# A change to a kernel

A Trainium2 kernel in Tile. Each change is traced through the code before it is run; then its result is given, and at the end why.

## The inputs

From the reference program:

~~~python
D_MODEL = 1024
BATCH = 1
SEQ = 256
DEPTH = 2
HEAD_DIM = 64
D_MIX = D_MODEL
N_HEADS_A = 4
N_HEADS_B = 4
N_HEADS_C = D_MIX // HEAD_DIM - N_HEADS_A - N_HEADS_B
ROPE_DIM = HEAD_DIM // 4
ROPE_THETA = 500000.0
MOBA_BLOCK = 256
MOBA_TOPK = 3
DSA_TOPK = 256
IDX_HEADS = 8
IDX_DIM = 64
Q_BLOCK = 128
D_FF = 2816
N_MOD = 9
RMS_EPS = 1e-6
NEG = -1e30
SPLIT_SIZES = (N_HEADS_A * HEAD_DIM, N_HEADS_A * HEAD_DIM, N_HEADS_A * HEAD_DIM,
               N_HEADS_B * HEAD_DIM, N_HEADS_B * HEAD_DIM, N_HEADS_B * HEAD_DIM,
               IDX_HEADS * IDX_DIM, IDX_DIM, IDX_HEADS,
               N_HEADS_C * HEAD_DIM, N_HEADS_C * HEAD_DIM, N_HEADS_C * HEAD_DIM)
D_IN = sum(SPLIT_SIZES)
DEPTH_2 = 4
N_MIXERS = 3
N_A = (DEPTH_2 + 2) // 3
N_B = (DEPTH_2 + 1) // 3
N_C = DEPTH_2 // 3
EPS = 1e-6
CONV_W = 4
N_MEM = 256
M_D_INNER = 2 * D_MODEL
M_HEAD_DIM = 64
M_HEADS = M_D_INNER // M_HEAD_DIM
M_GROUPS = 8
M_STATE = 128
M_IN = M_D_INNER + M_CONV_DIM + M_HEADS
def setup_inputs(seed=0):
    out = dict(first_inputs(seed))
    for name, value in second_inputs(seed + 1).items():
        if name != "x":
            out[name + "_2"] = value
    return out
def setup_inputs(seed=0):
    import zlib
    import numpy as np
    out = dict(_drawn_inputs(seed))
    spreads = {}
    factors = {'qk_g': 8.0,
     'out_g': 3.321,
     'ln_xattn_2': 8.0,
     'ln_mem_2': 8.0,
     'ln_ffn_2': 2.743,
     'm_conv_b_2': 6.522,
     'm_d_2': 4.96,
     'm_norm_w_2': 3.453,
     'h_lower_bounds_2': 8.0,
     'h_norm_w_2': 7.475,
     'g_a_log_2': 2.693,
     'g_norm_w_2': 8.0,
     'f_conv_b_2': 8.0}
    for name, (base, spread) in spreads.items():
        noise = np.random.default_rng([zlib.crc32(name.encode()), seed]).standard_normal(out[name].shape)
        drawn = base * np.exp(spread * noise) if base else spread * noise
        out[name] = __import__('jax').numpy.asarray(drawn.astype(out[name].dtype))
    for name, factor in factors.items():
        out[name] = (out[name] * factor).astype(out[name].dtype)
    return out
~~~

## The kernel

This version passes the check below. Parts that the changes do not touch are left out, as marked.

~~~python
from contextlib import ExitStack, contextmanager
import numpy as np
import concourse.bass as bass
import concourse.tile as tile
from concourse import mybir
F32 = mybir.dt.float32
F32R = mybir.dt.float32r
BF16 = mybir.dt.bfloat16
AF = mybir.ActivationFunctionType
OP = mybir.AluOpType
AX = mybir.AxisListType
PSUM = bass.MemoryType.PSUM
P = 128
T = 256
D = 1024
KC = D // P
FF = 2816
# ... lines 18 to 20 left out
BIG = -1e30
# ... lines 22 to 141 left out
class Normed:
    def __init__(self, net, e, sums, cols=False, out=None):
        self.net, self.e, self.sums, self.cols, self.out, self.r, self.then = net, e, sums, cols, out, None, None
    def finish(self):
        self.r = self.net.rstd(self.sums, self.cols, self.out)
        if self.then is not None:
            self.then()
class Net:
# ... lines 150 to 156 left out
        self.hp = pool("act", 1)
        self.tp = None
        self.ps = pool("ps", 2, space=PSUM)
        self.dp = pool("dram", 1, space=bass.MemoryType.DRAM)
        self.side = []
        self.pieces, self.share, self.first, self.r0 = 2, 0, False, None
# ... lines 163 to 168 left out
        before = self.tp
# ... lines 170 to 173 left out
    def name(self, s):
        self.n += 1
        return f"{s}{self.n}"
    def t(self, shape, tag, dtype=F32, bufs=None, pool=None):
        pool = pool or self.tp
        k = {} if bufs is None else {"bufs": bufs}
        return pool.tile(list(shape), dtype, tag=tag, name=self.name(tag), **k)
    def bank(self, tag, bufs):
        return self.ps.tile([P, 512], F32, tag=tag, name=self.name(tag), bufs=bufs)
    def acc_bank(self):
        return self.bank("acc", 4)
    def up_bank(self):
        return self.bank("up", 2)
    def ms_bank(self):
        return self.bank("ms", 2)
    def col(self, name, k=0, w=1):
        o = COFF[name] + k
        return self.cols[:, o : o + w]
    def split(self, src, hi, lo, engine=None):
        a = self.nc.scalar.activation(hi, src, AF.Copy)
        return a, (engine or self.nc.vector).tensor_tensor(lo, src, hi.bitcast(F32), op=OP.subtract)
    def slab(self, src, n=2048):
# ... lines 196 to 211 left out
    def up_slab(self, src):
        h, l = self.slab(src)
        return h.rearrange("p (k n) -> p k n", k=KC), l.rearrange("p (k n) -> p k n", k=KC)
    def down_slab(self, src):
        h, l = self.slab(src)
        return h.rearrange("p (k n) -> p k n", k=2), l.rearrange("p (k n) -> p k n", k=2)
    def mm(self, out, lhsT, rhs, start, stop):
        self.link(self.nc.tensor.matmul(out, lhsT=lhsT, rhs=rhs, start=start, stop=stop, skip_group_check=True))
# ... lines 220 to 224 left out
    def chained(self):
        before, self.chain = self.chain, True
        yield
        self.chain = before
# ... lines 229 to 232 left out
    def transpose(self, out, src, n=P):
        self.link(self.nc.tensor.transpose(out, src, self.ident[:n, :n]))
    def rsqrt(self, out, src, scale):
        self.act(out, src, AF.Ln, bias=self.eps, scale=scale)
        self.act(out, out, AF.Exp, scale=-0.5)
# ... lines 238 to 240 left out
        nc.vector.tensor_scalar(v, src, scale, EPS, op0=OP.mult, op1=OP.add)
# ... lines 242 to 252 left out
    def act(self, out, src, func, **k):
        name = "silu_and_others" if func == AF.Silu else "natural_log_exp_and_others"
        if name != self.table:
            self.loaded = self.nc.scalar.preload_act_table_set(name)
            for ins in self.used:
                self.after(self.loaded, ins)
            self.table, self.used = name, []
        self.used.append(self.after(self.nc.scalar.activation(out, src, func, **k), self.loaded))
    def silu(self, out, src, bias=0.0):
        self.act(out, src, AF.Silu, bias=bias)
# ... lines 263 to 277 left out
    def start_consts(self):
        nc, c = self.nc, self.cp
        self.ones = c.tile([P, P], F32, name="ones")
# ... lines 281 to 305 left out
        nc.vector.tensor_tensor(t, self.upper, self.ident, op=OP.subtract)
        nc.vector.tensor_scalar(self.causb, t, BIG, None, op0=OP.mult)
# ... lines 308 to 310 left out
        nc.vector.tensor_scalar(self.strictb, t, BIG, None, op0=OP.mult)
# ... lines 312 to 327 left out
        self.pieces = 2
# ... lines 329 to 390 left out
    def rstd(self, parts, cols=False, r=None):
        n = T + 2 if cols else T
        ss = self.ms_bank()[:, :n]
# ... lines 394 to 402 left out
    def parts_of(self, x, gain, eh, el, sums=True):
# ... lines 404 to 445 left out
    def scale(self, out, ps, r):
        n = out.shape[1]
        self.nc.vector.tensor_tensor(
            out, ps.rearrange("p (b t) -> p b t", b=n), r[:, :T].unsqueeze(1).to_broadcast([P, n, T]), op=OP.mult
        )
    def project(self, src, n, tag, bufs=2, bank=None):
        w = self.up_slab(src)
        ps = (bank or self.up_bank)()
        self.up_pair([ps[:, :T], ps[:, T:]], w, n)
        y = self.t([P, 2, T], tag, bufs=bufs)
        self.scale(y, ps, n.r)
        return y
    def accs(self):
        b = [self.acc_bank() for _ in range(4)]
        return [b[n // 2][:, (n % 2) * T : (n % 2 + 1) * T] for n in range(8)]
    def down_step(self, acc, w, j, g, first, last, banks=range(4)):
        for n in [2 * b + k for b in banks for k in range(2)]:
            c = slice(n * P, (n + 1) * P)
            self.mm3(acc[n], (w[0][:, j, c], w[1][:, j, c]), g, first and n % 2 == 0, last)
    def down_pair(self, acc, w, g, first, last):
        for banks in [range(b, b + 1) for b in range(4)] if last else [range(4)]:
            for j in range(2):
                self.down_step(acc, w, j, g(j), first and j == 0, last and j == 1, banks)
    def up_block(self, out, w, j, h, first, last=True):
        c = slice(j * P, (j + 1) * P)
        for k in range(KC):
            self.mm3(out, (w[0][:, k, c], w[1][:, k, c]), (h[0][:, k], h[1][:, k]), first and k == 0, last and k == KC - 1)
    def up_pair(self, out, w, n):
        if n.r is not None:
            for j in range(2):
                self.up_block(out[j], w, j, n.e, j == 0 or out[0].shape[-1] > T)
            return
        for high in (True, False):
            for k in range(KC):
                for j in range(2):
                    c = slice(j * P, (j + 1) * P)
                    if high:
                        self.mm(out[j], w[0][:, k, c], n.e[0][:, k], k == 0 and (j == 0 or out[0].shape[-1] > T), False)
                        self.mm(out[j], w[1][:, k, c], n.e[0][:, k], False, False)
                    else:
                        self.mm(out[j], w[0][:, k, c], n.e[1][:, k], False, k == KC - 1)
                if not high and k == 3:
                    with self.chained():
                        n.finish()
# ... lines 490 to 494 left out
    def residual(self, acc, gate=None):
        for n in range(8):
            if gate is None:
                self.nc.vector.tensor_tensor(self.x[:, n], acc[n], self.x[:, n], op=OP.add)
            else:
                self.nc.vector.scalar_tensor_tensor(
                    self.x[:, n], acc[n], gate[:, n : n + 1], self.x[:, n], op0=OP.mult, op1=OP.add
                )
    def glu(self, part, down, side):
        ns = FF // 256
# ... lines 505 to 508 left out
        for s in range(ns):
# ... lines 510 to 513 left out
            if s == 0:
                acc = self.accs()
# ... lines 516 to 521 left out
    def swiglu(self, l, i):
# ... lines 523 to 525 left out
        def part(s, g):
            s1 = self.t([P, 2, T], "s1")
            if s == 0:
                ps = [self.acc_bank() for _ in range(4)]
                for k, x in enumerate((w1, w3)):
                    w = self.up_slab(x[0])
                    self.up_pair([b[:, : T + 2] for b in ps[2 * k : 2 * k + 2]], w, e)
                self.early_done()
                y = self.t([P, 4, T], "gsc", bufs=1)
                c = self.t([P, 4], "gsh", bufs=1)
                for j in range(4):
                    self.scale(y[:, j : j + 1], ps[j][:, :T], e.r)
                    nc.vector.tensor_copy(c[:, j : j + 1], ps[j][:, T : T + 1])
                for j in range(2):
                    self.silu(s1[:, j], y[:, j], c[:, j : j + 1])
                    nc.vector.scalar_tensor_tensor(
                        g[:, j], y[:, 2 + j], c[:, 2 + j : 3 + j], s1[:, j], op0=OP.add, op1=OP.mult
                    )
                return
            ps = []
            for x in (w1, w3):
                w = self.up_slab(x[s])
                ps.append(self.up_bank())
                self.up_block(ps[-1][:, :T], w, 0, h, True)
                self.up_block(ps[-1][:, T:], w, 1, h, False)
            ps = [x.rearrange("p (b t) -> p b t", b=2) for x in ps]
            self.silu(s1, ps[0])
            nc.vector.tensor_tensor(g, ps[1], s1, op=OP.mult)
        acc = self.glu(part, a["w2"][l, i], lambda s: self.run_side(1 + s % 2))
# ... lines 555 to 558 left out
        ps = [self.up_bank()[:, :n] for _ in range(2)]
# ... lines 560 to 570 left out
    def rotate(self, q, t=None):
# ... lines 572 to 576 left out
        bc = lambda a, b: ro[:, :, a:b].unsqueeze(2).to_broadcast([P, z, n, b - a])
# ... lines 578 to 584 left out
        ps = self.up_bank()
        self.proj_pair(ps, self.up_slab(self.a["wtok"][l, n]), h)
        self.nc.scalar.activation(out, ps.rearrange("p (t n) -> p t n", t=2), AF.Copy)
    def qk_heads(self, l, n, k, h, dst):
# ... lines 589 to 591 left out
        sq = self.t([P, 2, T], "qsq", bufs=1)
        nc.gpsimd.tensor_tensor(sq, q, q, op=OP.mult)
        ss = self.t([P, 8], "qss")
# ... lines 595 to 599 left out
        nc.vector.tensor_tensor(q8, q8, r.unsqueeze(2).to_broadcast([P, 8, 64]), op=OP.mult)
# ... lines 601 to 608 left out
    def indexer(self, l, h):
# ... lines 610 to 613 left out
        for part in range(2):
# ... lines 615 to 637 left out
        for j in range(8):
# ... lines 639 to 644 left out
            for t, s in enumerate((slice(0, 128), slice(128, 384))):
                if j == 0:
                    nc.vector.tensor_scalar(sc[:, s], r[:, s], wi[:, t, j : j + 1], None, op0=OP.mult)
                else:
                    nc.vector.scalar_tensor_tensor(
                        sc[:, s], r[:, s], wi[:, t, j : j + 1], sc[:, s], op0=OP.mult, op1=OP.add
                    )
        bias = self.t([P, 384], "selb", BF16, bufs=1)
        for t, s in enumerate((slice(0, 128), slice(128, 384))):
            n = s.stop - s.start
            v = sc[:, s]
            nc.gpsimd.affine_select(
                v, v, pattern=[[-1, n]], compare_op=OP.is_ge, fill=BIG, base=t * P, channel_multiplier=1
# ... lines 658 to 662 left out
            nc.vector.tensor_scalar(bias[:, s], v, -2e38, BIG, op0=OP.is_gt, op1=OP.mult)
            nc.gpsimd.affine_select(
                bias[:, s], bias[:, s], pattern=[[-1, n]], compare_op=OP.is_ge, fill=BIG, base=t * P, channel_multiplier=1
            )
        return bias
    def softmax_head(self, qk, j, v, out, bias=None):
# ... lines 669 to 671 left out
        s = self.acc_bank()
        self.mm(s[:, 0:128], qk[o, p, 0:128], qk[o, 2 + p, 0:128], True, False)
        self.mm(s[:, 128:384], qk[o, p, 128:256], qk[o, 2 + p, :], False, False)
        if bias is None:
            self.mm(s[:, 0:128], self.identb, self.causb, False, True)
            self.mm(s[:, 256:384], self.identb, self.causb, False, True)
        else:
            self.mm(s[:, 0:384], self.identb, bias, False, True)
        m = self.t([P, 2], "smx")
        halves = (slice(0, 128), slice(128, 384))
        for t in range(2):
            nc.vector.tensor_reduce(m[:, t : t + 1], s[:, halves[t]], axis=AX.X, op=OP.max)
# ... lines 684 to 687 left out
        for t in range(2):
            self.act(
                e[:, halves[t]], s[:, halves[t]], AF.Exp, bias=nm[:, t : t + 1], scale=0.125, accum_out=l[:, t : t + 1]
# ... lines 691 to 693 left out
        for t in range(2):
            nc.vector.tensor_scalar(e[:, halves[t]], e[:, halves[t]], r[:, t : t + 1], None, op0=OP.mult)
# ... lines 696 to 702 left out
    def stick_head(self, q, k, v, out):
        nc = self.nc
        z = self.acc_bank()
# ... lines 706 to 712 left out
        self.act(e, e, AF.Exp, scale=-1.0)
        self.act(e, e, AF.Ln, bias=self.one, scale=1.0)
        sp = self.t([P, 384], "stp")
        nc.vector.scalar_tensor_tensor(sp, zz, 0.0, e, op0=OP.max, op1=OP.add)
# ... lines 717 to 720 left out
        self.act(a, zz, AF.Exp)
        self.mm(out, v[:, 0], a[:, 0:256], True, False)
        self.mm(out[:, 128:256], v[:, 1], a[:, 256:384], False, True)
    def head_norm(self, bank, l, p, oh, ol):
        nc = self.nc
        ps = bank[:, :T]
        sq = self.t([P, 2, T], "nsq", pool=self.hp, bufs=2)[:, 0]
        nc.scalar.activation(sq, ps, AF.Square)
        ss = bank[:, T:]
        self.mm(ss, self.block64, sq, False, True)
        r = self.t([P, T], "rstd", pool=self.hp, bufs=2)
        self.rsqrt(r, ss, 1.0 / 64)
        y = self.t([P, T], "hy", pool=self.hp, bufs=2)
        nc.vector.scalar_tensor_tensor(y, ps, self.col("out_g", l * 8 + p), r, op0=OP.mult, op1=OP.mult)
        self.split(y, oh[:, p], ol[:, p])
    def attention(self, l):
# ... lines 737 to 739 left out
        for p in range(2):
            w = self.up_slab(a["wqkc"][l, p])
            q = self.t([P, 2, T], "qkc")
            c = self.t([P, 2], "qkcs")
            ps = [self.acc_bank() for _ in range(2)]
            self.up_pair([b[:, : T + 2] for b in ps], w, e)
            for j in range(2):
                self.scale(q[:, j : j + 1], ps[j][:, :T], e.r)
                nc.vector.tensor_copy(c[:, j : j + 1], ps[j][:, T : T + 1])
                nc.gpsimd.tensor_scalar(q[:, j], q[:, j], c[:, j : j + 1], (0.125, 1.0)[j], op0=OP.add, op1=OP.mult)
            qkc.append(q)
# ... lines 751 to 753 left out
    def attention_heads(self, l, h, qkc):
# ... lines 755 to 757 left out
        bias = self.indexer(l, h)
        vc = self.t([P, 2, 512], "vc", bufs=1)
        for z in range(2):
# ... lines 761 to 769 left out
            for p in range(2):
                o = self.ms_bank()
                for j in range(2):
                    hd = 2 * p + j
                    self.softmax_head(
                        qk, hd, v[:, :, hd * 64 : hd * 64 + 64], o[64 * j : 64 * j + 64, :T], bias if z else None
                    )
                self.head_norm(o, l, 2 * z + p, oh, ol)
        for p in range(4):
            if p < 2:
                q = qkc[p]
            else:
                w = self.up_slab(a["wqkc"][l, p])
                qk = self.up_bank()
                self.up_block(qk[:, :T], w, 0, h, True)
                self.up_block(qk[:, T:], w, 1, h, False)
                q = self.t([P, 2, T], "qkd")
                nc.scalar.activation(q[:, 0], qk[:, :T], AF.Copy, scale=0.125)
                nc.scalar.activation(q[:, 1], qk[:, T:], AF.Copy)
            o = self.ms_bank()
            for j in range(2):
                hd = 2 * p + j
                r = slice(64 * j, 64 * j + 64)
                self.stick_head(q[r, 0], q[r, 1], vc[:, :, hd * 64 : hd * 64 + 64], o[r, :T])
            self.head_norm(o, l, 4 + p, oh, ol)
            self.run_side(2)
        self.out_proj(a["wout"][l], oh, ol, 4, self.mod_gate(l, 1, 1.0))
    def mem_load(self):
        m = self.t([P, KC, T], "mem", bufs=1)
        src = self.a["memT"].rearrange("p (k t) -> p k t", k=KC)
        for k in range(0, KC, 2):
            self.nc.sync.dma_start(m[:, k : k + 2], src[:, k : k + 2])
        return m
    def kv(self, i, m=None):
        nc, a = self.nc, self.a
        e = [self.t([P, KC, T], "m" + k, F32R, bufs=b) for k, b in (("h", 2), ("l", 1))]
        m = self.mem_load() if m is None else m
        n = Normed(self, e, self.parts_of(m, self.col("ln_mem", 8 * i, 8), *e, self.memr is None), True, self.memr_tile)
        n.r = self.memr
        for s in range(4):
            w = self.up_slab(a["xk"][i, s])
            ps = self.up_bank()
            self.up_pair([ps[:, :T], ps[:, T:]], w, n)
            self.memr = r = n.r
            k = self.t([P, 2, T], "kvo")
            self.scale(k, ps, r)
            nc.sync.dma_start(self.keys[i][:, s * 512 : (s + 1) * 512], k.rearrange("p b t -> p (b t)"))
            yield
        for s in range(4):
            ps = self.up_bank()
            self.proj_pair(ps, self.up_slab(a["xv"][i, s]), e)
            v = self.t([P, 2, T], "kvo")
            for t in range(2):
                nc.scalar.activation(v[:, t], ps[:, t * T : (t + 1) * T], AF.Copy, scale=r[:, T + t : T + t + 1])
# ... lines 824 to 835 left out
    def cross(self, i):
# ... lines 837 to 841 left out
        n = self.norm(self.col("ln_xattn", 8 * i, 8))
        oh = self.t([P, 8, T], "xoh", F32R, bufs=1)
        ol = self.t([P, 8, T], "xol", F32R, bufs=1)
        self.pieces = 4
        with self.chained():
            heads = [self.cross_head(hd, kT, v, n, a["xq"][i, hd], oh, ol) for hd in range(4)]
            def go(*hs):
                for h in hs:
                    next(heads[h], None)
            go(0, 0, 1, 1, 0, 2, 2, 0, 1, 3, 0, 3, 1, 2)
            acc = self.accs()
            w = [self.down_slab(a["xo"][i, s]) for s in range(2)]
            def down(s, j):
                self.down_step(acc, w[s], j, (oh[:, 2 * s + j], ol[:, 2 * s + j]), s == 0 and j == 0, False)
# ... lines 856 to 863 left out
            w.append(self.down_slab(a["xo"][i, 2]))
# ... lines 865 to 867 left out
            w = self.down_slab(a["xo"][i, 3])
            self.down_pair(acc, w, lambda j: (oh[:, 6 + j], ol[:, 6 + j]), False, True)
            self.residual(acc)
        self.pieces = 2
    def cross_head(self, hd, kT, v, n, src, oh, ol):
        nc = self.nc
        kv = []
        for x, tag in ((kT[:, 2 * hd : 2 * hd + 2], "xk"), (v[:, :, hd * T : (hd + 1) * T], "xv")):
            hi, lo = (self.t([P, 2, T], tag + k, F32R) for k in "hl")
            nc.scalar.activation(hi, x, AF.Copy)
            nc.gpsimd.tensor_tensor(lo, x, hi.bitcast(F32), op=OP.subtract)
            kv.append((hi, lo))
        (kh, kl), (vh, vl) = kv
        w = self.up_slab(src)
        ps = self.up_bank()
        if n.r is None:
            self.up_pair([ps[:, :T], ps[:, T:]], w, n)
            yield
        else:
            self.up_block(ps[:, :T], w, 0, n.e, True)
            yield
            self.up_block(ps[:, T:], w, 1, n.e, False)
        q = self.t([P, 2, T], "xq")
        self.scale(q, ps, n.r)
        qh, ql = (self.t([P, 2, T], "xq" + k, F32R) for k in "hl")
        self.split(q, qh, ql)
        yield
        bank = (self.acc_bank if hd < 2 else self.up_bank)()
        s = bank.rearrange("p (t m) -> p t m", t=2)
        for t in range(2):
            c = slice(t * P, (t + 1) * P)
            for b in range(2):
                self.mm3(
                    s[:, t], (qh[:, b, c], ql[:, b, c]), (kh[:, b], kl[:, b]),
                    t == 0 and b == 0, b == 1,
                )
        m = self.t([P, 2], "smx")
        nc.vector.tensor_reduce(m, s, axis=AX.X, op=OP.max)
        nm = self.t([P, 2], "snm")
        nc.vector.tensor_scalar(nm, m, -0.0625, None, op0=OP.mult)
        e = self.t([P, 2, T], "xe")
        l = self.t([P, 2], "sml")
        for t in range(2):
            self.act(e[:, t], s[:, t], AF.Exp, bias=nm[:, t : t + 1], scale=0.0625, accum_out=l[:, t : t + 1])
        r = self.t([P, 2], "smr")
        nc.vector.reciprocal(r, l)
        nc.vector.tensor_tensor(e, e, r.unsqueeze(2).to_broadcast([P, 2, T]), op=OP.mult)
        yield
        for mb in range(2):
            for t in range(2):
                k = (2 * mb + t) * P
                self.transpose(bank[:, k : k + P], e[:, t, mb * P : (mb + 1) * P])
        ph, pl = (self.t([P, 2, T], "xp" + k, F32R) for k in "hl")
        self.split(bank.rearrange("p (m t) -> p m t", m=2), ph, pl)
        yield
        o = self.ms_bank()
        for b in range(2):
            c = slice(b * P, (b + 1) * P)
            for mb in range(2):
                self.mm3(
                    o[:, b * T : (b + 1) * T], (vh[:, mb, c], vl[:, mb, c]), (ph[:, mb], pl[:, mb]),
                    b == 0 and mb == 0, mb == 1,
                )
        k = slice(2 * hd, 2 * hd + 2)
        self.split(o.rearrange("p (b t) -> p b t", b=2), oh[:, k], ol[:, k])
    def softplus(self, out, v, bias, n, tag):
        nc = self.nc
        e = self.t([P, T], tag)[:n]
        nc.scalar.activation(out, v, AF.Identity, bias=bias)
        nc.scalar.activation(e, out, AF.Abs)
        self.act(e, e, AF.Exp, scale=-1.0)
        self.act(e, e, AF.Ln, bias=self.one[:n])
        nc.vector.scalar_tensor_tensor(out, out, 0.0, e, op0=OP.max, op1=OP.add)
# ... lines 941 to 951 stand in the diff
        self.softplus(dd[:32], dt, self.col("m_dt_bias", ia)[:32], 32, "mspe")
# ... lines 953 to 1049 stand in the diff
                o = yp[64 * j : 64 * j + 64, b * T : (b + 1) * T]
                self.mm(o, xd[:, 0, k], ms[k][:, 0:256], b == 0, False)
# ... lines 1052 to 1076 stand in the diff
        lbs = self.col("h_lb", 0, 32).rearrange("p (l n) -> p l n", l=DEPTH2)
        mx = self.t([P, 8], "lbm", bufs=1)
        nc.vector.tensor_tensor(mx, lbs[:, 0], lbs[:, 1], op=OP.max)
        for l in range(2, DEPTH2):
            nc.vector.tensor_tensor(mx, mx, lbs[:, l], op=OP.max)
        le = self.t([P, DEPTH2, 8], "lbe", bufs=1)
        nc.vector.tensor_tensor(le, lbs, mx.unsqueeze(1).to_broadcast([P, DEPTH2, 8]), op=OP.subtract)
        self.act(le, le, AF.Exp)
        den = self.t([P, 8], "lbd", bufs=1)
        nc.vector.tensor_reduce(den, le.rearrange("p l n -> p n l"), axis=AX.X, op=OP.add)
        nc.vector.reciprocal(den, den)
        lb = self.t([P, 8], "lb", bufs=1)
        nc.vector.tensor_reduce(lb, le[:, 1 : i + 1].rearrange("p l n -> p n l"), axis=AX.X, op=OP.add)
        nc.vector.tensor_tensor(lb, lb, den, op=OP.mult)
        ln1 = self.t([P, 8], "lbn", bufs=1)
        self.act(ln1, lb, AF.Ln, bias=self.one, scale=-1.0)
        zeroed = self.t([P, 4, 512], "hz", bufs=1)
        nc.gpsimd.memset(zeroed, 0.0)
        yh = self.t([P, 8, T], "hyh", F32R, bufs=1)
        yl = self.t([P, 8, T], "hyl", F32R, bufs=1)
        self.pieces, self.share = 4, 1
        with self.chained():
            pairs = [self.hgrn_pair(p, n, lb, ln1, zeroed, yh, yl) for p in range(4)]
            turns = {}
            for p in range(4):
                for k in (3, 4, 6, 7, 8, 10, 11):
                    turns.setdefault(8 * p + k, []).append(pairs[p])
            acc = w = None
            for k in range(40):
                if k < 32:
                    next(pairs[k // 8])
                else:
                    s, j = divmod(k - 32, 2)
                    if k == 32:
                        acc = self.accs()
                    if j == 0:
                        w = self.down_slab(a["hout"][0, s])
                    if s < 3:
                        self.down_step(acc, w, j, (yh[:, 2 * s + j], yl[:, 2 * s + j]), k == 32, False)
                    elif j:
                        self.down_pair(acc, w, lambda j: (yh[:, 2 * s + j], yl[:, 2 * s + j]), False, True)
                for g in turns.get(k, []):
                    next(g)
            self.residual(acc)
        self.pieces, self.share = 2, 0
    def hgrn_project(self, src, n, tag, bufs):
        w = self.up_slab(src)
        ps = self.up_bank()
        if n.r is None:
            self.up_pair([ps[:, :T], ps[:, T:]], w, n)
            yield
        else:
            self.up_block(ps[:, :T], w, 0, n.e, True)
            yield
            self.up_block(ps[:, T:], w, 1, n.e, False)
        y = self.t([P, 2, T], tag, bufs=bufs)
        self.scale(y, ps, n.r)
        return y.rearrange("p b t -> p (b t)")
    def hgrn_pair(self, p, n, lb, ln1, zeroed, yh, yl):
        nc, a = self.nc, self.a
        src = lambda k: a["hin"][0, 4 * p + k]
        f = yield from self.hgrn_project(src(0), n, "hf", 1)
        e = self.t([P, 512], "he", bufs=1)
        self.act(e, f, AF.Exp, scale=-1.0)
        nc.vector.tensor_scalar(e, e, 1e35, 0.0, op0=OP.min, op1=OP.max)
        n1, n2 = self.t([P, 512], "hn1", bufs=1), self.t([P, 512], "hn2", bufs=1)
        for j in range(2):
            s = slice(j * T, (j + 1) * T)
            self.act(n1[:, s], e[:, s], AF.Ln, bias=self.one, scale=lb[:, 2 * p + j : 2 * p + j + 1])
        self.act(n2, e, AF.Ln, bias=self.one)
# ... lines 1147 to 1150 left out
        qc = yield from self.hgrn_project(src(1), n, "hqc", 2)
        yield
        tr = self.ms_bank()
# ... lines 1154 to 1158 left out
        gs = self.hgrn_project(src(2), n, "hg", 2)
        next(gs)
        yield
        gc = self.acc_bank()
# ... lines 1163 to 1166 left out
        self.act(e1, gc, AF.Exp)
# ... lines 1168 to 1173 left out
        nc.vector.tensor_tensor(r, r, n4[:, :, 1:4, 0], op=OP.add)
        self.act(r, r, AF.Exp)
        kc = self.t([P, 512], "hkc", bufs=1)
        for j in range(2):
            s = slice(j * T, (j + 1) * T)
            self.act(kc[:, s], u[:, s], AF.Exp, bias=ln1[:, 2 * p + j : 2 * p + j + 1])
        yield
        try:
            next(gs)
        except StopIteration as x:
            gs = x.value
        self.silu(qc, qc)
        self.silu(gs, gs)
        nc.vector.scalar_tensor_tensor(qc, qc, 128**-0.5, e1, op0=OP.mult, op1=OP.mult)
        yield
        w = self.up_slab(src(3))
        ps = self.up_bank()
        self.proj_half(ps, w, n.e, 0)
        yield
        tr = self.ms_bank()
# ... lines 1194 to 1205 left out
        for t in range(2):
            nc.scalar.activation(v[:, t], ps[:, t * T : (t + 1) * T], AF.Copy, scale=n.r[:, T + t : T + t + 1])
        yield
        am = (self.acc_bank if p < 3 else self.up_bank)()
# ... lines 1210 to 1214 left out
        mask = self.tri64.bitcast(mybir.dt.uint32)
        for b in range(4):
            nc.vector.copy_predicated(att[:, b // 2, b % 2], mask, am[:, b * P : (b + 1) * P])
        yield
        ups = [(self.acc_bank if p < 3 else self.ms_bank)() for _ in range(2)]
# ... lines 1220 to 1224 left out
        o = (self.acc_bank if p < 3 else self.up_bank)()
# ... lines 1226 to 1232 left out
        for c in range(3):
            s = self.t([P, 2, P], "hs", bufs=3)
            rb = r[:, :, c : c + 1].to_broadcast([P, 2, P])
            if c == 0:
                nc.vector.tensor_tensor(s, up[c], rb, op=OP.mult)
            else:
                nc.vector.tensor_tensor(s, up[c], st[-1], op=OP.add)
                nc.vector.tensor_tensor(s, s, rb, op=OP.mult)
            st.append(s)
# ... lines 1242 to 1246 left out
        sq = self.t([P, 2, T], "nsq", pool=self.hp, bufs=2).rearrange("p b t -> p (b t)")
        nc.scalar.activation(sq, o, AF.Square)
        yield
        ss = self.ms_bank()
        self.mm(ss, self.ones, sq, True, True)
        rs = self.t([P, 512], "hrs", bufs=1)
        self.rsqrt(rs, ss, 1.0 / P)
        y = rs
        nc.vector.scalar_tensor_tensor(y, o, self.col("h_norm_w"), rs, op0=OP.mult, op1=OP.mult)
        nc.gpsimd.tensor_tensor(y, y, gs, op=OP.mult)
        k = slice(2 * p, 2 * p + 2)
        self.split(y.rearrange("p (h t) -> p h t", h=2), yh[:, k], yl[:, k])
        yield
    def gdn(self, i):
        nc, a = self.nc, self.a
        h = self.norm(self.col("ln_mix", 8 * i, 8))
        d = {
# ... lines 1264 to 1268 left out
            "rec": self.dp.tile([8, P, 8, P], F32, name="grec"),
        }
        self.pieces = 4
        with self.chained(), self.phase("gvalues"):
# ... lines 1273 to 1277 left out
            with self.phase("gkeys"):
                self.share = 1
                gates = self.gdn_gates(h, d)
                turns = {1: [gates], 4: [gates], 5: [gates]}
                for n in range(0, 8, 2):
                    for k, g in ((6, n), (6, n + 1), (8, n), (9, n + 1)):
                        turns.setdefault(2 * n + k, []).append(keys[g])
                for k in range(22):
                    next(half)
                    for g in turns.get(k, []):
                        next(g, None)
            self.share = 3
            with self.phase("gsolve"):
                for k, _ in enumerate(self.gdn_solve(d)):
                    if k % 2:
                        next(half)
                for _ in range(6):
                    next(half)
            self.share = 1
            with self.phase("gcombine"):
                pool = self.tp
                groups = [self.gdn_combine(d, q, pool) for q in range(8)]
                for _ in range(5):
                    for q in groups[:4]:
                        next(q)
                    next(half, None)
                for _ in half:
                    pass
                with self.phase("gheads"):
                    acc, w, y = None, None, {}
                    heads = [self.gdn_head(n, vt, z, d, y) for n in range(16)]
                    for k in range(39):
                        for n in range(max(0, (k - 4) // 2), min(15, k // 2) + 1):
                            next(heads[n], None)
                        if k < 5:
                            for q in groups[4:]:
                                next(q)
                        if k >= 7:
                            n, q = divmod(k - 7, 2)
                            if k == 7:
                                acc = self.accs()
                            if q == 0 and n % 2 == 0:
                                w = self.down_slab(a["gout"][0, n // 2])
                            self.down_step(acc, w, n % 2, y[n], n == 0, n == 15, range(2 * q, 2 * q + 2))
                    self.residual(acc)
        self.pieces, self.share = 2, 0
    def gdn_halves(self, keys, values):
        turned = []
        for g in (keys, values):
            for n in range(0, len(g), 2):
                a, b = g[n : n + 2]
                next(a)
                yield
                next(a)
                yield
                next(b)
                for x in turned:
                    next(x, None)
                yield
                next(b)
                next(a)
                next(b)
                turned = [a, b] if g is values else []
                yield
        for x in turned:
            next(x, None)
        yield
    def gdn_project(self, src, h):
        w = self.up_slab(src)
        ps = self.up_bank()
        if h.r is None:
            self.up_pair([ps[:, :T], ps[:, T:]], w, h)
            yield
        else:
            self.up_block(ps[:, :T], w, 0, h.e, True)
            yield
            self.up_block(ps[:, T:], w, 1, h.e, False)
        y = self.t([P, 2, T], "gpr", pool=self.gp)
        self.scale(y, ps, h.r)
        return y
    def gdn_gates(self, h, d):
        nc = self.nc
        w = [x.rearrange("p (k n) -> p k n", k=KC) for x in self.slab(self.a["gab"][0], KC * P)]
        ps = self.up_bank()[:, :T]
        self.up_block(ps, w, 0, h.e, True)
# ... lines 1363 to 1366 left out
        nc.scalar.activation(g, g, AF.Identity, bias=self.col("g_dt_bias")[32:48])
        nc.scalar.activation(e, g, AF.Abs)
        self.act(e, e, AF.Exp, scale=-1.0)
        self.act(e, e, AF.Ln, bias=self.one[32:48])
# ... lines 1371 to 1385 left out
        sm = self.ms_bank()
# ... lines 1387 to 1391 left out
    def gdn_key(self, n, h, d):
# ... lines 1393 to 1399 left out
        sq = self.t([P, 2, T], "nsq", pool=self.hp, bufs=2)
        nc.scalar.activation(sq, y, AF.Square)
        yield
        ss = self.ms_bank()
# ... lines 1404 to 1412 left out
        hd = slice(2 * n, 2 * n + 2)
# ... lines 1414 to 1424 left out
        dp = self.acc_bank()
# ... lines 1426 to 1434 left out
        dc = self.t([P, 2, 2, P], "gdc", bufs=1)
# ... lines 1436 to 1476 left out
    def gdn_combine(self, d, q, pool):
# ... lines 1478 to 1483 left out
        at = self.t([P, 4, P], "gat", bufs=4, pool=pool)
# ... lines 1485 to 1532 left out
    def gdn_head(self, n, vts, zs, d, out):
# ... lines 1534 to 1544 left out
        o, ss = b[:, :T], b[:, T:]
# ... lines 1546 to 1565 left out
        sq = self.t([P, 2, T], "nsq", pool=self.hp, bufs=2)[:, 0]
# ... lines 1567 to 1576 left out
    def conv(self, ps, name, k0, width, nblk, blk, out, bias=None):
        nc = self.nc
        w = lambda j: self.col(name, k0 + j * nblk + blk)
        if bias is None:
            nc.scalar.activation(out, ps, AF.Copy, scale=w(width - 1))
        else:
            nc.scalar.activation(out, ps, AF.Identity, bias=bias, scale=w(width - 1))
        for j in range(1, width):
            nc.vector.scalar_tensor_tensor(
                out[:, j:], ps[:, : T - j], w(width - 1 - j), out[:, j:], op0=OP.mult, op1=OP.add
            )
    def conv_glu(self, i, more=False):
        a = self.a
        n = self.norm(self.col("ln_ffn", 8 * i, 8))
        def part(s, g):
            gate = self.project(a["fg"][i, s], n, "fgs")
            up = self.project(a["fu"][i, s], n, "fus")
            s1 = self.t([P, 2, T], "s1")
            for j in range(2):
                blk = 2 * s + j
                self.conv(gate[:, j], "f_conv_w", i * 66, 3, 22, blk, s1[:, j], self.col("f_conv_b", i * 22 + blk))
            self.silu(s1, s1)
            self.nc.vector.tensor_tensor(g, up, s1, op=OP.mult)
# ... lines 1600 to 1676 left out
~~~

## The check

Each version is built for the chip and then run in the instruction-level simulator with its race detector on. The run must end, and the outputs must be finite and agree with the reference within bounds. A version can fail by a data race, a semaphore race, a deadlock, NaN or inf, wrong values, a read of memory that it has not written, or a refusal by the build. The simulator fills memory that was never written with NaN and refuses most reads of bytes that still belong to an earlier tile. Tile gives a tile its slot at its first write; tiles of one tag take their slots in the order in which the code first writes them, while other ready work may be reordered; a deadlock over slots is found when the kernel is built. The race detector takes semaphore waits and drains, with what follows from them, as order. Queue order serves between TensorE's matmuls and transposes, except in the row-tile case below; on another engine it does not order a compute instruction's write after an earlier compute instruction's read, whatever the distance. It also counts as data races, when nothing orders them, two engines on one PSUM bank and 32-partition quadrant, reads included; two matmuls from different row tiles of one tiling mode into one bank and quadrant; and two Pool instructions in which different Q7 cores both read or both write the same 16 partitions, the cores being counted from each operand's start partition. A wait on an engine's compute instruction covers its earlier compute instructions. Most reads of SBUF or PSUM bytes last written under another tensor's name are refused, padding included.

## Change 1, to the kernel above

~~~diff
--- before.py
+++ after.py
@@ -941,11 +941,46 @@
     def mamba(self, i):
         nc, a, ia = self.nc, self.a, i // 3
         n = self.norm(self.col("ln_mix", 8 * i, 8))
+        d = {
+            "dt": self.t([P, 2, 64], "mdk", bufs=1),
+            "ns": self.t([P, 2, 32], "mns", bufs=1),
+            "sums": self.dp.tile([32, T], F32, name=self.name("mad")),
+            "yh": self.t([P, 16, T], "myh", F32R, bufs=1),
+            "yl": self.t([P, 16, T], "myl", F32R, bufs=1),
+        }
+        self.pieces, self.share = 4, 1
+        with self.chained():
+            groups = [self.mamba_group(ia, g, n, d) for g in range(8)]
+            steps = self.mamba_steps(ia, n, d)
+            turns = {1: [steps], 2: [steps], 3: [steps]}
+            for g in range(8):
+                for k in (7, 9, 10, 13):
+                    turns.setdefault(6 * g + k, []).append(groups[g])
+            acc = w = None
+            for k in range(64):
+                if k < 48:
+                    next(groups[k // 6])
+                else:
+                    s, j = divmod(k - 48, 2)
+                    part = lambda j: (d["yh"][:, 2 * s + j], d["yl"][:, 2 * s + j])
+                    if k == 48:
+                        acc = self.accs()
+                    if j == 0:
+                        w = self.down_slab(a["mout"][ia, s])
+                    if s < 7:
+                        self.down_step(acc, w, j, part(j), k == 48, False)
+                    elif j:
+                        self.down_pair(acc, w, part, False, True)
+                for g in turns.get(k, []):
+                    next(g, None)
+            self.residual(acc)
+        self.pieces, self.share = 2, 0
+    def mamba_steps(self, ia, n, d):
+        nc, a = self.nc, self.a
         w = self.slab(a["mdt"][ia], KC * P)
         w = [v.rearrange("p (k n) -> p k n", k=KC) for v in w]
         ps = self.up_bank()[:, :T]
         self.up_block(ps, w, 0, n.e, True)
-        n.finish()
         dd = self.t([64, T], "mdd", bufs=1)
         dt = self.t([32, T], "mdt", bufs=1)
         nc.vector.tensor_tensor(dt, ps[:32], n.r[:32, :T], op=OP.mult)
@@ -953,97 +988,95 @@
         na = self.t([P, 1], "mna", bufs=1)[:32]
         self.act(na, self.col("m_a_log", ia)[:32], AF.Exp)
         nc.vector.tensor_scalar(dd[32:], dd[:32], na, -1.0, op0=OP.mult, op1=OP.mult)
+        yield
         tr = self.ms_bank()
         for t in range(2):
             self.transpose(tr[:, 64 * t : 64 * t + 64], dd[:, t * P : (t + 1) * P], 64)
-        dk = self.t([P, 2, 64], "mdk", bufs=1)
+        dk = d["dt"]
         nc.vector.tensor_copy(dk, tr[:, :128].rearrange("p (t c) -> p t c", t=2))
+        yield
         sm = self.ms_bank()
         tri = (self.lstrict, self.upper)
         for t in range(2):
             self.mm(sm[:, 32 * t : 32 * t + 32], tri[t], dk[:, t, 32:], t == 0, True)
         for t in range(2):
             self.mm(sm[:32, 128 + P * t : 256 + P * t], dk[:, t, 32:], tri[t], False, True)
-        ns = self.t([P, 2, 32], "mns", bufs=1)
-        nc.vector.tensor_copy(ns[:, 0], sm[:, 0:32])
-        nc.vector.tensor_scalar(ns[:, 1], sm[:, 32:64], -1.0, None, op0=OP.mult)
+        nc.vector.tensor_copy(d["ns"][:, 0], sm[:, 0:32])
+        nc.vector.tensor_scalar(d["ns"][:, 1], sm[:, 32:64], -1.0, None, op0=OP.mult)
         at = self.t([32, T], "mat", bufs=1)
         nc.vector.tensor_scalar(at[:, :P], sm[:32, 128:256], -1.0, None, op0=OP.mult)
         nc.vector.tensor_copy(at[:, P:], sm[:32, 256:384])
-        ad = self.dp.tile([32, T], F32, name=self.name("mad"))
-        nc.sync.dma_start(ad, at)
-        mask = self.t([P, 3, P], "mmask", bufs=1)
-        for k, m in enumerate((self.upper, self.ones, self.upper)):
-            nc.gpsimd.tensor_copy(mask[:, k], m)
-        yh = self.t([P, 16, T], "myh", F32R, bufs=1)
-        yl = self.t([P, 16, T], "myl", F32R, bufs=1)
-        mask = mask.rearrange("p a t -> p (a t)")
-        v = [self.mamba_project(ia, 0, k, n) for k in range(3)]
-        tail = None
-        with self.chained():
-            for g in range(8):
-                u = []
-                steps = self.mamba_group(ia, g, v, tail, dk, ns, ad, mask, yh, yl)
-                for k in range(3):
-                    if g < 7:
-                        u.append(self.mamba_project(ia, g + 1, k, n))
-                    r = next(steps)
-                v, tail = u, r
-        tail()
-        self.out_proj(a["mout"][ia], yh, yl, 8)
+        nc.sync.dma_start(d["sums"], at)
+        yield
     def out_proj(self, w, gh, gl, n, gate=None):
         acc = self.accs()
         for s in range(n):
             ws = self.down_slab(w[s])
             self.down_pair(acc, ws, lambda j: (gh[:, 2 * s + j], gl[:, 2 * s + j]), s == 0, s == n - 1)
         self.residual(acc, gate)
-    def mamba_project(self, ia, g, k, n):
-        y = self.project(self.a["min"][ia, 3 * g + k], n, ("mps", "mps", "mz")[k], bank=(self.up_bank, self.acc_bank)[k % 2])
-        if k == 2:
-            return y
-        blks = ((2 * g, 2 * g + 1), (16 + g, 24 + g))[k]
-        v, y = y, self.t([P, 2, T], ("mx", "mbc")[k])
-        for b in range(2):
-            self.conv(
-                v[:, b], "m_conv_w", ia * 128, 4, 32, blks[b], y[:, b], self.col("m_conv_b", ia * 32 + blks[b])
+    def halves(self, src, n, tag, bufs, bank=None):
+        w = self.up_slab(src)
+        ps = (bank or self.up_bank)()
+        if n.r is None:
+            self.up_pair([ps[:, :T], ps[:, T:]], w, n)
+            yield
+        else:
+            self.up_block(ps[:, :T], w, 0, n.e, True)
+            yield
+            self.up_block(ps[:, T:], w, 1, n.e, False)
+        y = self.t([P, 2, T], tag, bufs=bufs)
+        self.scale(y, ps, n.r)
+        return y
+    def mamba_group(self, ia, g, n, d):
+        nc = self.nc
+        src = lambda k: self.a["min"][ia, 3 * g + k]
+        col = lambda name, k, w=1: self.col(name, ia * {"m_conv_b": 32}.get(name, 16) + k, w)
+        v = []
+        for s, blks in enumerate(((2 * g, 2 * g + 1), (16 + g, 24 + g))):
+            ps = yield from self.halves(src(s), n, "mps", 2, (self.up_bank, self.acc_bank)[s])
+            y = self.t([P, 2, T], ("mx", "mbc")[s])
+            for b in range(2):
+                self.conv(ps[:, b], "m_conv_w", ia * 128, 4, 32, blks[b], y[:, b], col("m_conv_b", blks[b]))
+            v.append(y)
+            yield
+        x, bc = v
+        z = yield from self.halves(src(2), n, "mz", 2)
+        for y in (x, bc, z):
+            self.silu(y, y)
+        dc = self.t([P, 4, T], "mbd")
+        nc.sync.dma_start(dc, d["sums"][4 * g : 4 * g + 4].unsqueeze(0).to_broadcast([P, 4, T]))
+        d2 = self.t([P, 4, P], "mbe", bufs=1)
+        for out, src in ((d2, dc[:, :, P:]), (dc[:, :, :P], dc[:, :, :P])):
+            nc.gpsimd.affine_select(
+                out, src, pattern=[[0, 4], [1, P]], compare_op=OP.is_ge, fill=BIG, base=0, channel_multiplier=-1
             )
-        return y
-    def mamba_group(self, ia, g, v, tail, dk, ns, ad, mask, yh, yl):
-        nc = self.nc
-        x, bc, z = v
-        d = self.t([P, 4, T], "mbd")
-        nc.sync.dma_start(d, ad[4 * g : 4 * g + 4].unsqueeze(0).to_broadcast([P, 4, T]))
-        for y in v:
-            self.silu(y, y)
+        ms = []
+        for k in range(4):
+            hd = 4 * g + k
+            m = self.t([P, 384], "mm", bufs=4)
+            self.act(m[:, :T], dc[:, k], AF.Exp, bias=d["ns"][:, 0, hd : hd + 1])
+            self.act(m[:, T:], d2[:, k], AF.Exp, bias=d["ns"][:, 1, hd : hd + 1])
+            ms.append(m)
+        yield
         tr = self.ms_bank()
         for t in range(2):
             for b in range(2):
                 k = t * 256 + b * P
                 self.transpose(tr[:, k : k + P], x[:, b, t * P : (t + 1) * P])
+        cb = self.ms_bank()
+        self.mm(cb[:, 0:256], bc[:, 0, 0:P], bc[:, 1], True, True)
+        self.mm(cb[:, 256:384], bc[:, 0, P:], bc[:, 1, P:], False, True)
         xd = self.t([P, 2, 4, 64], "mxd")
         nc.vector.tensor_tensor(
             xd, tr.rearrange("p (t h d) -> p t h d", t=2, h=4),
-            dk[:, :, 4 * g : 4 * g + 4].unsqueeze(3).to_broadcast([P, 2, 4, 64]), op=OP.mult,
+            d["dt"][:, :, 4 * g : 4 * g + 4].unsqueeze(3).to_broadcast([P, 2, 4, 64]), op=OP.mult,
         )
-        cb = self.ms_bank()
-        self.mm(cb[:, 0:256], bc[:, 0, 0:P], bc[:, 1], True, True)
-        self.mm(cb[:, 256:384], bc[:, 0, P:], bc[:, 1, P:], False, True)
-        cbs = self.t([P, 384], "mcb")
-        nc.vector.tensor_tensor(cbs, cb[:, 0:384], mask, op=OP.mult)
-        if tail is not None:
-            tail()
+        nc.gpsimd.tensor_tensor(x, x, col("m_d", 2 * g, 2).unsqueeze(2).to_broadcast([P, 2, T]), op=OP.mult)
+        for m in ms:
+            nc.vector.tensor_tensor(m, m, cb[:, 0:384], op=OP.mult)
+        yield
         y = self.t([P, 2, T], "my")
-        yp = self.acc_bank()
-        ms = []
-        for k in range(4):
-            hd = 4 * g + k
-            m = self.t([P, 384], "mm", bufs=4)
-            nc.vector.tensor_scalar(m[:, :T], d[:, k], ns[:, 0, hd : hd + 1], 0.0, op0=OP.add, op1=OP.min)
-            nc.vector.tensor_scalar(m[:, T:], d[:, k, P:], ns[:, 1, hd : hd + 1], 0.0, op0=OP.add, op1=OP.min)
-            self.act(m, m, AF.Exp)
-            nc.vector.tensor_tensor(m, m, cbs, op=OP.mult)
-            ms.append(m)
-        yield
+        yp = (self.acc_bank if g < 7 else self.up_bank)()
         for b in range(2):
             for j in range(2):
                 k = 2 * b + j
@@ -1052,25 +1085,22 @@
                 self.mm(o[:, P:], xd[:, 1, k], ms[k][:, 256:384], False, True)
             if b == 0:
                 yield
-        nc.vector.tensor_tensor(x, x, self.col("m_d", ia * 16 + 2 * g, 2).unsqueeze(2).to_broadcast([P, 2, T]), op=OP.mult)
         nc.vector.tensor_tensor(y, yp.rearrange("p (b t) -> p b t", b=2), x, op=OP.add)
         nc.gpsimd.tensor_tensor(y, y, z, op=OP.mult)
         sq = self.t([P, 2, T], "nsq", pool=self.hp, bufs=2)
         nc.scalar.activation(sq, y, AF.Square)
         nc.gpsimd.tensor_tensor(sq[:, 0], sq[:, 0], sq[:, 1], op=OP.add)
-        def finish():
-            ss = self.ms_bank()[:, :T]
-            self.mm(ss, self.ones, sq[:, 0], True, True)
-            r = self.t([P, T], "rstd", pool=self.hp, bufs=2)
-            self.rsqrt(r, ss, 1.0 / 256)
-            for b in range(2):
-                f = self.t([P, T], "hy", pool=self.hp, bufs=2)
-                k = 2 * g + b
-                nc.vector.scalar_tensor_tensor(
-                    f, y[:, b], self.col("m_norm_w", ia * 16 + k), r, op0=OP.mult, op1=OP.mult
-                )
-                self.split(f, yh[:, k], yl[:, k])
-        yield finish
+        yield
+        ss = self.ms_bank()[:, :T]
+        self.mm(ss, self.ones, sq[:, 0], True, True)
+        r = self.t([P, T], "rstd", pool=self.hp, bufs=2)
+        self.rsqrt(r, ss, 1.0 / 256)
+        for b in range(2):
+            f = self.t([P, T], "hy", pool=self.hp, bufs=2)
+            k = 2 * g + b
+            nc.vector.scalar_tensor_tensor(f, y[:, b], col("m_norm_w", k), r, op0=OP.mult, op1=OP.mult)
+            self.split(f, d["yh"][:, k], d["yl"][:, k])
+        yield
     def hgrn(self, i):
         nc, a = self.nc, self.a
         n = self.norm(self.col("ln_mix", 8 * i, 8), True)
~~~

### Trace

1. The diff, hunk by hunk.
- Hunk 1: `mamba` allocates `mdk`, `mns`, DRAM `mad`, `myh`, `myl`, and drives 8 group generators, `steps` and the down projection over 64 turns inside `chained()`. `pieces, share = 4, 1`. The explicit `n.finish()` is removed.
- Hunk 2a: `mamba_steps` gains three yields. The `mmask` tile and `mamba_project` go; `halves` comes in.
- Hunk 2b: `mamba_group` builds the decay with `affine_select` on `mbd` and the new `mbe`, then Exp with bias `ns`. The `min 0` clamp and `mcb` go. `x * m_d` moves to GpSimd. `yp` takes an up bank for g = 7.
- Hunk 3: `finish` is inlined behind a yield.

2. Does `n.r` exist before `mamba_steps` reads it? At k=0, group 0 enters `halves` with `n.r is None` and calls `up_pair`, which runs `n.finish()` at `not high and k == 3`. `steps` is first advanced at k=1, so `n.r[:32, :T]` is set by then.

3. Count of `next` calls per group. The segments are:
- N1 x first half; N2 x second half and conv
- N3, N4 the same for bc
- N5 z first half; N6 z second half, silu, decay
- N7 transposes, `cb`, `xd`; N8 `yp` b=0; N9 b=1 and gate; N10 norm, ending in `yield`.

The main loop gives 6 calls at k=6g..6g+5, and the turns give 4 at 6g+7, +9, +10, +13. That is ten calls for ten yields. For g=7 the turns fall at 49, 51, 52, 55, all below 64. `steps` runs at k=1, 2, 3, so `ns` and `mad` are written at k=3, before group 0 reads them at k=5. `mdk` is written at k=2 and first read at k=7.

4. Down projection. At k=48+2s+j it reads `yh[:, 2s+j]`, which group s wrote at 6s+13.
- s=0: read at 48, written at 13.
- s=5: read at 58, written at 43.
- s=6: read at 60, written at 49.
- s=7: read at 63, written at 55.

`part` is used in the same trip, so its late-bound `s` is correct. `start` is set only for `n % 2 == 0` at k=48, one clear per bank.

5. PSUM slots.
- acc, 4 slots: `bc` of group g lives k=6g+2..6g+3 and `yp` lives 6g+9..6g+10, so at most two are live. The last, `yp` of group 6, is read at k=46, before `accs()` at 48.
- Group 7 uses up for `yp` at k=51, after its z bank was scaled at k=47, so it does not wait on the four held acc banks.
- up, 2 slots: x at k=0..1, `steps` written and read within k=1, z at 4..5.
- ms, 2 slots: N10 of group g-1 and N7 of group g share k=6g+7, with the older group first in the list. `ss` is read by `rsqrt` in its own segment, `tr` by `xd`, `cb` by the four multiplies. No cycle forms.

6. SBUF slots.
- `mm`, bufs 4: written at 6g+5, last read at 6g+10, next written at 6g+11.
- `mx`: lives 6g+1..6g+10 and the next but one is written at 6g+13. `mz` lives 6g+5..6g+10 and `my` 6g+10..6g+13. These need two slots at most. The pool default is left out.
- `nsq`: written at 6g+10, read at 6g+13.
- Space: `mbe` adds 2 KiB, while `mmask` and `mcb` go. The total cannot be formed.

7. Operands. GpSimd touches `dc`, `d2`, `x`, `y`, all SBUF. `tensor_tensor(m, m, cb[:, 0:384])` has one PSUM input, which the Trainium skill's page "PSUM — Partial Sum Buffer" allows VectorE. `cb` is read only by VectorE. The `col` lambda gives stride 32 for `m_conv_b` and 16 otherwise, matching the removed offsets. The in-place `x * m_d` is traced after the four transposes that read `x`, and `xd` comes from `tr`, so the scaling does not leak into `xd`.

8. The two selects. The first reads `dc[:, :, P:]` and writes `d2`; the second works in place on `dc[:, :, :P]`. The bytes are disjoint, and all operands start at partition 0 with 128 partitions, so each Q7 core keeps its own 16 partitions. The predicate is `0 - p + t >= 0`, keeping t ≥ p. This sign convention agrees with `pattern=[[-1, n]]`, `channel_multiplier=1` in the indexer, which keeps key ≤ query. With `m[s, t]` having the source on the partition, t ≥ s is the causal side with the diagonal kept. Filled entries give exp(-1e30 + ns) = 0.

9. Can the exponent overflow without the clamp? Let a = `dd[32:]` = -dt·exp(a_log) ≤ 0. The tiles `lstrict` and `upper` are built in lines left out; `causb = (upper - ident) * BIG` needs a closer look.
- In `softmax_head`, `s` has the query on the partition (`lhsT` is q), and `mm(s, identb, causb)` adds `causb[q, k]`. Masking k > q means `upper[p, c] = 1` for c ≥ p. The old mask `upper` on `m[s, t]` also keeps t ≥ s, as in step 8.
- Block t=1: `sm[m, 32:64]` = Σ_{k ≤ m} a, so `ns1[s]` = -cum(s), and `at[:, P:]` = cum(t) within block 1. The sum is cum(t) - cum(s) ≤ 0 for t ≥ s.
- Block t=0, taking `lstrict[k, m] = 1` for k > m as the name and signs imply: `ns0[s]` = Σ_{k>s} a and `at[:, :P]` = -Σ_{k>t} a. The sum is Σ_{s<k≤t} a ≤ 0.
- Off-diagonal block: `ns0[s]` + cum(t) ≤ 0, unmasked, as the old `ones` block was.

On kept entries the clamp only removed rounding-sized positives. On the diagonal the two matmul sums may differ by fp32 rounding, so exp lands within a small relative error of 1. No entry reaches inf, and 0 times a finite `cb` is 0.

10. `cb` accumulation. The first matmul has `start=True` and clears the bank's bits; the second writes columns 256:384 with bits clear and so overwrites. Only 0:384 is read. In `yp`, `b == 0` starts each 64-partition half, and columns T: find cleared bits at b=1; no other matmul enters that bank between k=6g+9 and 6g+10.

11. Chain order and table loads. `link`, `slab` and the meaning of `share` are left out. The chain follows trace order, and steps 3 to 6 found every read traced after its write and every slot released before its reuse is traced. `act` orders a load after earlier users only. N6 switches to silu and back to exp once. DRAM `mad` is written by `dma_start(d["sums"], at)` at k=3 and read by a DMA at k=5; it is a pool tile, so Tile adds the completion wait.

12. Weighing. No printed line shows a certain fault. The riskiest new access is the unclamped `self.act(m[:, :T], dc[:, k], AF.Exp, bias=...)`, closed by the `fill=BIG` select on `dc[:, :, :P]` and the non-positive sums of step 9. Next comes a slot deadlock at k=48..55, closed by `(self.acc_bank if g < 7 else self.up_bank)()`. The remaining risk lies in SBUF space and the unseen helpers. The forecast is a pass.

Verdict before the run: it passes the check (chance of passing: 80 in 100).

### Result

The version passed the check.

## Why change 1 passed

A near version produced NaN or inf:

~~~text
NonfiniteError: dt.float32@mbd1722_14468_set:[[1024, 128], [1, 256]]_acted has 99 nonfinite elements, 0.3021240234375%
~~~

From that version to this one:

~~~diff
--- before.py
+++ after.py
@@ -946,10 +946,7 @@
             "ns": self.t([P, 2, 32], "mns", bufs=1),
             "sums": self.dp.tile([32, T], F32, name=self.name("mad")),
-            "mask": self.t([P, 3, P], "mmask", bufs=1),
             "yh": self.t([P, 16, T], "myh", F32R, bufs=1),
             "yl": self.t([P, 16, T], "myl", F32R, bufs=1),
         }
-        for k, m in enumerate((self.upper, self.ones, self.upper)):
-            nc.gpsimd.tensor_copy(d["mask"][:, k], m)
         self.pieces, self.share = 4, 1
         with self.chained():
@@ -1049,4 +1046,9 @@
         dc = self.t([P, 4, T], "mbd")
         nc.sync.dma_start(dc, d["sums"][4 * g : 4 * g + 4].unsqueeze(0).to_broadcast([P, 4, T]))
+        d2 = self.t([P, 4, P], "mbe", bufs=1)
+        for out, src in ((d2, dc[:, :, P:]), (dc[:, :, :P], dc[:, :, :P])):
+            nc.gpsimd.affine_select(
+                out, src, pattern=[[0, 4], [1, P]], compare_op=OP.is_ge, fill=BIG, base=0, channel_multiplier=-1
+            )
         ms = []
         for k in range(4):
@@ -1054,5 +1056,5 @@
             m = self.t([P, 384], "mm", bufs=4)
             self.act(m[:, :T], dc[:, k], AF.Exp, bias=d["ns"][:, 0, hd : hd + 1])
-            self.act(m[:, T:], dc[:, k, P:], AF.Exp, bias=d["ns"][:, 1, hd : hd + 1])
+            self.act(m[:, T:], d2[:, k], AF.Exp, bias=d["ns"][:, 1, hd : hd + 1])
             ms.append(m)
         yield
@@ -1071,8 +1073,6 @@
         )
         nc.gpsimd.tensor_tensor(x, x, col("m_d", 2 * g, 2).unsqueeze(2).to_broadcast([P, 2, T]), op=OP.mult)
-        cbs = self.t([P, 384], "mcb")
-        nc.vector.tensor_tensor(cbs, cb[:, 0:384], d["mask"].rearrange("p a t -> p (a t)"), op=OP.mult)
         for m in ms:
-            nc.vector.scalar_tensor_tensor(m, m, 1.0, cbs, op0=OP.min, op1=OP.mult)
+            nc.vector.tensor_tensor(m, m, cb[:, 0:384], op=OP.mult)
         yield
         y = self.t([P, 2, T], "my")
~~~

The change drops the clamp `op1=OP.min` that stood before `AF.Exp`, so the exponent `dc + ns` must be bounded by other lines. It sums the non-positive `dd[32:]` over the positions between source and target, and is non-positive only for t ≥ s. In the two diagonal blocks the entries with t < s carry the opposite sign and grow with distance.

The near version fed those entries of the first block to `self.act(m[:, :T], dc[:, k], AF.Exp, ...)` unmasked, and those of the second to `self.act(m[:, T:], dc[:, k, P:], AF.Exp, ...)`, and applied `op0=OP.min` and `mmask` afterwards. The message names `mbd` with pattern `[[1024, 128], [1, 256]]`, that is `dc[:, k]` (rows of 4 × 256 elements, 256 read), and reports 99 nonfinite elements of 128 × 256 = 32768, 0.302%. The message gives no positions, but among the inputs of this Exp the repair changes only the t < s entries of `dc[:, :, :P]`, so the 99 lie there, as overflowed exps.

The same Exp line stands here, protected by the `affine_select` loop, which writes `fill=BIG` where t − p < 0: in place on `dc[:, :, :P]`, and into `d2` for the second block, leaving `dc[:, :, P:]` unmasked for the off-diagonal block. Those entries become exp(−1e30 + ns) = 0.

The rule comes from the message: a nonfinite activation result stops the run even when a later `min` would bound it. Whether the near version's output would be wrong on a chip is not run.

The trace in hindsight. Step 9 decided it, with step 8: the select fills t < s with `BIG` before Exp, and kept entries sum non-positive terms. The near version's message confirms this as the real risk. One sentence of step 3 is false, without effect on the verdict: `mdk` is not first read at k=7, since `mamba_steps` itself reads it at k=3 as `dk[:, t, 32:]` in the `sm` matmuls; that read still follows the write at k=2. Step 9 took `lstrict` from its name and inferred `upper` from `causb`, both built in left-out lines; step 6 rested on the unseen pool default for `mx` and `my`; step 11 on unseen `link`, `slab` and `share`. The result settles these for the check: values agree, SBUF space suffices, the build finds no slot deadlock at k=48 to 55, and the race detector accepts the selects and the `mad` round trip.

To carry over. When a change removes or postpones a clamp on the argument of an Exp, work out the argument's sign on every entry, the masked ones included, and check that the mask or fill is applied before the activation, since this check stops at a nonfinite activation result.
